# Scratch storage for the weight sums of the paired seven-product MLP in layer 1

A Trainium2 kernel in Tile, reviewed for correctness before it was run.

## The reference

~~~python
import jax, jax.numpy as jnp
from jax import lax
import numpy as np
D_MODEL = 1024
BATCH = 1
SEQ = 1024
DEPTH = 2
DEC_BATCH = 8
DEC_SEQ = 1
PAST_LEN = 8192
PAGE_SIZE = 128
N_MIXERS = 2
N_CONV_LAYERS = (DEPTH + 1) // 2
N_RWKV_LAYERS = DEPTH // 2
N_META = 16
CONV_WIDTH = 31
CONV_BUF = CONV_WIDTH - 1
HEAD_SIZE = 64
N_HEADS = D_MODEL // HEAD_SIZE
D_FF = 4 * D_MODEL
DECAY_LORA = 64
AAA_LORA = 64
GATE_LORA = 128
RMS_EPS = 1e-6
LN_EPS = 1e-5
GN_EPS = 64e-5
L2_EPS = 1e-12
kernel_name = "hybrid_conformer_conv_rwkv7_step"
def _rmsnorm(x, g):
    xf = x.astype(jnp.float32)
    y = xf * lax.rsqrt(jnp.mean(xf * xf, axis=-1, keepdims=True) + RMS_EPS)
    return (y * g.astype(jnp.float32)).astype(x.dtype)
def _conformer_conv(h, buf, w_pw1, b_pw1, w_dw, b_dw, ln_g, ln_b, w_pw2, b_pw2):
    u = h @ w_pw1 + b_pw1
    u = u[..., :D_MODEL] * jax.nn.sigmoid(u[..., D_MODEL:])
    full = jnp.concatenate([buf.astype(u.dtype), u], axis=1)
    c = lax.conv_general_dilated(
        full, w_dw[:, None, :].astype(full.dtype), window_strides=(1,), padding='VALID',
        dimension_numbers=('NWC', 'WIO', 'NWC'), feature_group_count=D_MODEL) + b_dw
    cf = c.astype(jnp.float32)
    mu = jnp.mean(cf, axis=-1, keepdims=True)
    var = jnp.mean(jnp.square(cf - mu), axis=-1, keepdims=True)
    cn = ((cf - mu) * lax.rsqrt(var + LN_EPS) * ln_g.astype(jnp.float32) + ln_b.astype(jnp.float32)).astype(h.dtype)
    out = jax.nn.silu(cn) @ w_pw2 + b_pw2
    return out, full[:, -CONV_BUF:]
def _wkv7_step(S, inp):
    r_t, w_t, k_t, v_t, kk_t, a_t = inp
    sa = jnp.einsum('bhvk,bhk->bhv', S, -kk_t)
    S = (S * w_t[:, :, None, :] + sa[..., None] * (kk_t * a_t)[:, :, None, :]
         + v_t[..., None] * k_t[:, :, None, :])
    y = jnp.einsum('bhvk,bhk->bhv', S, r_t)
    return S, y
def _rwkv7(h, shift_prev, S0, x_mix, w_r, w_k, w_v, w_o, w0, w1, w2, a0, a1, a2,
           g1, g2, k_k, k_a, r_k, gn_g, gn_b):
    B, T, _ = h.shape
    f32 = jnp.float32
    prev = jnp.concatenate([shift_prev[:, None, :].astype(h.dtype), h[:, :-1]], axis=1)
    xx = prev - h
    xr = h + xx * x_mix[0]
    xw = h + xx * x_mix[1]
    xk = h + xx * x_mix[2]
    xv = h + xx * x_mix[3]
    xa = h + xx * x_mix[4]
    xg = h + xx * x_mix[5]
    r = (xr @ w_r).astype(f32)
    k = (xk @ w_k).astype(f32)
    v = (xv @ w_v).astype(f32)
    w_log = -jax.nn.softplus(-(w0 + jnp.tanh(xw @ w1) @ w2).astype(f32)) - 0.5
    decay = jnp.exp(-jnp.exp(w_log))
    a = jax.nn.sigmoid((a0 + (xa @ a1) @ a2).astype(f32))
    g = jax.nn.sigmoid(xg @ g1) @ g2
    hs = (B, T, N_HEADS, HEAD_SIZE)
    kk = (k * k_k.astype(f32)).reshape(hs)
    kk = kk / jnp.maximum(jnp.sqrt(jnp.sum(kk * kk, axis=-1, keepdims=True)), L2_EPS)
    k = k * (1.0 + (a - 1.0) * k_a.astype(f32))
    r, k, v, decay, a = (t.reshape(hs) for t in (r, k, v, decay, a))
    xs = tuple(jnp.moveaxis(t, 1, 0) for t in (r, decay, k, v, kk, a))
    S_final, ys = lax.scan(_wkv7_step, S0.astype(f32), xs)
    y = jnp.moveaxis(ys, 0, 1)
    mu = jnp.mean(y, axis=-1, keepdims=True)
    var = jnp.mean(jnp.square(y - mu), axis=-1, keepdims=True)
    yn = ((y - mu) * lax.rsqrt(var + GN_EPS)).reshape(B, T, D_MODEL)
    yn = yn * gn_g.astype(f32) + gn_b.astype(f32)
    bonus = (jnp.sum(r * k * r_k.astype(f32), axis=-1, keepdims=True) * v).reshape(B, T, D_MODEL)
    out = ((yn + bonus).astype(h.dtype) * g) @ w_o
    return out, h[:, -1], S_final.astype(S0.dtype)
def _sqrelu_mlp(h, w_in, w_out):
    return jnp.square(jax.nn.relu(h @ w_in)) @ w_out
def _trunk(h, conv_bufs, shift_bufs, wkv_states, norm_mix, norm_mlp, norm_final,
           conv_params, rwkv_params, w_mlp_in, w_mlp_out):
    new_conv, new_shift, new_wkv = [], [], []
    for i in range(DEPTH):
        j = i // N_MIXERS
        hn = _rmsnorm(h, norm_mix[i])
        if i % N_MIXERS == 0:
            out, buf = _conformer_conv(hn, conv_bufs[j], *[p[j] for p in conv_params])
            new_conv.append(buf)
        else:
            out, sh, S = _rwkv7(hn, shift_bufs[j], wkv_states[j], *[p[j] for p in rwkv_params])
            new_shift.append(sh)
            new_wkv.append(S)
        h = h + out
        h = h + _sqrelu_mlp(_rmsnorm(h, norm_mlp[i]), w_mlp_in[i], w_mlp_out[i])
    return (_rmsnorm(h, norm_final), jnp.stack(new_conv, 0), jnp.stack(new_shift, 0),
            jnp.stack(new_wkv, 0))
def setup_inputs(seed: int = 0) -> dict:
    key = jax.random.key(seed)
    ks = iter(jax.random.split(key, 64))
    D = D_MODEL
    NC = N_CONV_LAYERS
    NR = N_RWKV_LAYERS
    def nrm(shape, scale):
        return jax.random.normal(next(ks), shape, jnp.float32) * scale
    def uni(shape, lo, hi):
        return jax.random.uniform(next(ks), shape, jnp.float32, lo, hi)
    return {
        "x_prompt": nrm((BATCH, SEQ, D), 1.0),
        "x_sample": nrm((DEC_BATCH, DEC_SEQ, D), 1.0),
        "state_conv": nrm((NC, DEC_BATCH, CONV_BUF, D), 0.5),
        "state_shift": nrm((NR, DEC_BATCH, D), 1.0),
        "state_wkv": nrm((NR, DEC_BATCH, N_HEADS, HEAD_SIZE, HEAD_SIZE), 0.3),
        "meta_tokens": nrm((N_META, D), 1.0),
        "norm_mix": 1.0 + nrm((DEPTH, D), 0.05),
        "norm_mlp": 1.0 + nrm((DEPTH, D), 0.05),
        "norm_final": 1.0 + nrm((D,), 0.05),
        "conv_w_pw1": nrm((NC, D, 2 * D), D ** -0.5),
        "conv_b_pw1": nrm((NC, 2 * D), 0.02),
        "conv_w_dw": nrm((NC, CONV_WIDTH, D), CONV_WIDTH ** -0.5),
        "conv_b_dw": nrm((NC, D), 0.02),
        "conv_ln_g": 1.0 + nrm((NC, D), 0.05),
        "conv_ln_b": nrm((NC, D), 0.02),
        "conv_w_pw2": nrm((NC, D, D), D ** -0.5),
        "conv_b_pw2": nrm((NC, D), 0.02),
        "rwkv_x_mix": uni((NR, 6, D), 0.0, 1.0),
        "rwkv_w_r": nrm((NR, D, D), D ** -0.5),
        "rwkv_w_k": nrm((NR, D, D), D ** -0.5),
        "rwkv_w_v": nrm((NR, D, D), D ** -0.5),
        "rwkv_w_o": nrm((NR, D, D), D ** -0.5),
        "rwkv_w0": uni((NR, D), -3.0, 1.0),
        "rwkv_w1": nrm((NR, D, DECAY_LORA), 0.5 * D ** -0.5),
        "rwkv_w2": nrm((NR, DECAY_LORA, D), 0.5 * DECAY_LORA ** -0.5),
        "rwkv_a0": nrm((NR, D), 0.1),
        "rwkv_a1": nrm((NR, D, AAA_LORA), 0.5 * D ** -0.5),
        "rwkv_a2": nrm((NR, AAA_LORA, D), 0.5 * AAA_LORA ** -0.5),
        "rwkv_g1": nrm((NR, D, GATE_LORA), D ** -0.5),
        "rwkv_g2": nrm((NR, GATE_LORA, D), GATE_LORA ** -0.5),
        "rwkv_k_k": 0.85 + nrm((NR, D), 0.05),
        "rwkv_k_a": 1.0 + nrm((NR, D), 0.05),
        "rwkv_r_k": nrm((NR, N_HEADS, HEAD_SIZE), 0.1),
        "rwkv_gn_g": 1.0 + nrm((NR, D), 0.05),
        "rwkv_gn_b": nrm((NR, D), 0.02),
        "w_mlp_in": nrm((DEPTH, D, D_FF), D ** -0.5),
        "w_mlp_out": nrm((DEPTH, D_FF, D), D_FF ** -0.5),
    }
def reference(x_prompt, x_sample, state_conv, state_shift, state_wkv, meta_tokens,
              norm_mix, norm_mlp, norm_final,
              conv_w_pw1, conv_b_pw1, conv_w_dw, conv_b_dw, conv_ln_g, conv_ln_b,
              conv_w_pw2, conv_b_pw2,
              rwkv_x_mix, rwkv_w_r, rwkv_w_k, rwkv_w_v, rwkv_w_o, rwkv_w0, rwkv_w1, rwkv_w2,
              rwkv_a0, rwkv_a1, rwkv_a2, rwkv_g1, rwkv_g2, rwkv_k_k, rwkv_k_a, rwkv_r_k,
              rwkv_gn_g, rwkv_gn_b,
              w_mlp_in, w_mlp_out):
    conv_params = (conv_w_pw1, conv_b_pw1, conv_w_dw, conv_b_dw, conv_ln_g, conv_ln_b,
                   conv_w_pw2, conv_b_pw2)
    rwkv_params = (rwkv_x_mix, rwkv_w_r, rwkv_w_k, rwkv_w_v, rwkv_w_o, rwkv_w0, rwkv_w1, rwkv_w2,
                   rwkv_a0, rwkv_a1, rwkv_a2, rwkv_g1, rwkv_g2, rwkv_k_k, rwkv_k_a, rwkv_r_k,
                   rwkv_gn_g, rwkv_gn_b)
    B = x_prompt.shape[0]
    dt = x_prompt.dtype
    meta = jnp.broadcast_to(meta_tokens[None].astype(dt), (B, N_META, D_MODEL))
    hp = jnp.concatenate([meta, x_prompt], axis=1)
    zero_conv = jnp.zeros((N_CONV_LAYERS, B, CONV_BUF, D_MODEL), dt)
    zero_shift = jnp.zeros((N_RWKV_LAYERS, B, D_MODEL), dt)
    zero_wkv = jnp.zeros((N_RWKV_LAYERS, B, N_HEADS, HEAD_SIZE, HEAD_SIZE), state_wkv.dtype)
    yp, conv_prompt, shift_prompt, wkv_prompt = _trunk(
        hp, zero_conv, zero_shift, zero_wkv, norm_mix, norm_mlp, norm_final,
        conv_params, rwkv_params, w_mlp_in, w_mlp_out)
    y_prompt = yp[:, N_META:]
    y_sample, conv_sample, shift_sample, wkv_sample = _trunk(
        x_sample, state_conv, state_shift, state_wkv, norm_mix, norm_mlp, norm_final,
        conv_params, rwkv_params, w_mlp_in, w_mlp_out)
    return (y_prompt, y_sample, conv_prompt, shift_prompt, wkv_prompt,
            conv_sample, shift_sample, wkv_sample)
_drawn_inputs = setup_inputs
def setup_inputs(seed=0):
    import zlib
    import numpy as np
    out = dict(_drawn_inputs(seed))
    spreads = {}
    factors = {'conv_b_pw1': 2.681, 'conv_ln_b': 3.063, 'rwkv_gn_g': 3.55, 'rwkv_gn_b': 8.0}
    for name, (base, spread) in spreads.items():
        noise = np.random.default_rng([zlib.crc32(name.encode()), seed]).standard_normal(out[name].shape)
        drawn = base * np.exp(spread * noise) if base else spread * noise
        out[name] = __import__('jax').numpy.asarray(drawn.astype(out[name].dtype))
    for name, factor in factors.items():
        out[name] = (out[name] * factor).astype(out[name].dtype)
    return out
~~~

## The kernel before

This version deadlocked:

~~~text
DeadlockException: Deadlock detected!
Tile wo1_0_1_raw_25383 (needed by I-25384, InstDMACopy from kernel.py::127) is waiting for a slot of tag 'raw' of pool 'wrawd' (bufs=5); all of that tag's slots are held by wi1_0_raw_24890, wi1_1_raw_24892, wi1_2_raw_24903, wi1_3_raw_24905, wo1_0_0_raw_25309.
Tile swlo_24886 (needed by I-24907, InstTensorTensor from kernel.py::1668) is waiting for a slot of tag 'wlo' of pool 'wsps' (bufs=1); all of that tag's slots are held by swlo_24885.
Tile swhi_24883 (needed by I-24897, InstTensorTensor from kernel.py::1671) is waiting for a slot of tag 'whi' of pool 'wsps' (bufs=1); all of that tag's slots are held by swhi_24884.
Tile wi1_0_4_hi_25209 (needed by I-25211, InstTensorCopy from kernel.py::185) is waiting for a slot of tag 'whi' of pool 'wspf' (bufs=4); all of that tag's slots are held by wi1_0_1_hi_25087, wi1_0_2_hi_25125, wi1_0_6_hi_25173, wi1_0_7_hi_24898.
If the tiles on a line above must be live at the same time, raise bufs= for their tag or give some of them another tag.
  line 1803, in kernel: with tile.TileContext(nc, schedule_with_timeline_sim=True) as tc:
~~~

Parts that the change does not touch are left out, as marked.

~~~python
from contextlib import ExitStack, nullcontext
from itertools import chain, cycle
import concourse.bass as bass
import concourse.tile as tile
from concourse import mybir
from concourse.masks import make_identity
F32 = mybir.dt.float32
F32R = mybir.dt.float32r
BF16 = mybir.dt.bfloat16
AF = mybir.ActivationFunctionType
ALU = mybir.AluOpType
AX = mybir.AxisListType
PSUM = bass.MemoryType.PSUM
P = 128
D = 1024
KT = D // P
DFF = 4096
META = 16
SEQ = 1024
DEC = 8
NP_TOK = META + SEQ
T = NP_TOK + DEC
CW = 31
CB = CW - 1
HS = 64
NCH = 1 + SEQ // HS
# ... lines 27 to 30 left out
CHUNKS = [(1, 4), (5, 4), (9, 4), (13, 4)]
N2 = 352
G2 = [(16, 328), (344, 352), (696, 352)]
DECAY_SCALE = 0.6065306597126334
RMS_EPS = 1e-6
LN_EPS = 1e-5
GN_EPS = 64e-5
L2_EPS = 1e-12
HALF = [slice(0, HS), slice(HS, P)]
def hybrid_step(tc, x_prompt, x_sample, state_conv, state_shift, state_wkv, meta_tokens,
# ... lines 41 to 50 left out
    with ctx:
        def pool(stack, name, bufs, **kw):
            return stack.enter_context(tc.tile_pool(name=name, bufs=bufs, reuse_waits="tile", **kw))
        consts = pool(ctx, "consts", 1)
        ident = consts.tile([P, P], F32, name="ident")
        make_identity(nc, ident)
        ones_d = consts.tile([P, P], F32, name="ones_d")
        nc.vector.memset(ones_d, 1.0 / D)
        eps_t = consts.tile([P, 4], F32, name="eps_t")
# ... lines 60 to 63 left out
        d_x2 = dram.tile([P, KT, G0[2][1]], F32, name="d_x2")
        d_h = dram.tile([P, KT, T], F32, name="d_h")
        d_hn = dram.tile([P, KT, T], F32, name="d_hn")
        d_ab = dram.tile([NCH, P, KT, 2, 2 * HS], F32, name="d_ab")
        d_v = dram.tile([NCH * HS, D], F32, name="d_v")
        d_bv = dram.tile([P, KT, T], F32, name="d_bv")
        d_g = dram.tile([P, KT, T], F32, name="d_g")
        d_y = dram.tile([DEC, D], F32, name="d_y")
        d_z = dram.tile([P, KT, T], F32, name="d_z")
        d_n = dram.tile([NCH, KT, P, 32], F32, name="d_n")
        d_p = dram.tile([NCH, KT, P, 32], F32, name="d_p")
        d_dec = dram.tile([6, DEC, D], F32, name="d_dec")
        d_lr = dram.tile([P, KT, 2, P], F32, name="d_lr")
# ... lines 77 to 102 left out
        pvec = consts.tile([P, ntile * P], F32, name="pvec")
# ... lines 104 to 112 left out
        def stat(name, tag, bufs, w=None):
            return cur["stat"].tile([P, w or cur["n"]], F32, name=name, tag=tag, bufs=bufs)
# ... lines 115 to 119 left out
        kept_place = tc.keep_in_program_order
        def split(hi, lo, src, eng_lo):
            nc.scalar.copy(hi, src)
            return eng_lo.tensor_sub(lo, src, hi.bitcast(F32))
        def load_raw(src, shape, name):
            a, b = shape
            raw = cur["raw"].tile([P, 8 * P], F32, name=f"{name}_raw", tag="raw")
            nc.sync.dma_start(raw[:, :a * b].rearrange("p (a b) -> p a b", a=a), src)
            return raw
        def load_w(src, shape, name, eng_lo, tag="w", raw=None, keep=False):
# ... lines 130 to 132 left out
            if "slot" in cur:
                hi, lo = cur["slot"](name)
            else:
                nb = cur["bufs"][tag]
                hi = cur["wsp"].tile([P, 8 * P], F32R, name=f"{name}_hi", tag=tag + "h", bufs=nb)
                lo = cur["wsp"].tile([P, 8 * P], F32R, name=f"{name}_lo", tag=tag + "l", bufs=nb)
            cast = nc.scalar.copy(hi[:, :a * b], raw[:, :a * b])
            if keep:
                kept_place(cast)
            step = 2 * P if eng_lo is nc.gpsimd else a * b
            for c in range(0, a * b, step):
                cs = slice(c, min(c + step, a * b))
                eng_lo.tensor_sub(lo[:, cs], raw[:, cs], hi[:, cs].bitcast(F32))
            v = lambda t: t[:, :a * b].rearrange("p (a b) -> p a b", a=a)
            return v(hi), v(lo)
        def col_src(w, m):
            return w[:, m * P:(m + 1) * P].rearrange("(k p) c -> p k c", p=P)
# ... lines 150 to 164 left out
        UK = KT // 2
        def bank(name, tag="mm"):
            return cur[tag].tile([P, 512], F32, name=name, tag=tag)
# ... lines 168 to 174 left out
        def block_of(w, k):
            hi, lo = w[k // UK] if isinstance(w, list) else w
            k = k % UK if isinstance(w, list) else k
            return hi[:, k, :], lo[:, k, :]
        def unit(src, name, keep=False):
            if not cur.get("pair"):
                cur["pair"] = [t[:, i * UK * P:(i + 1) * UK * P] for t in cur["slot"](name) for i in range(2)]
            hi, lo = cur["pair"].pop(0), cur["pair"].pop(len(cur["pair"]) // 2)
            a, b = src.shape[1:]
            hv, lv = (t.rearrange("p (a b) -> p a b", a=a) for t in (hi, lo))
            cast = nc.scalar.copy(hv, src)
            if keep:
# ... lines 187 to 193 left out
        def new_acts(pl, name, nmax):
            return [[pl.tile([P, nmax], F32R, name=f"{name}_{q}{k}", tag=f"act{q}{k}") for k in range(KT)] for q in "hl"]
        def new_act(pl, name, nmax, tag="act"):
            return (pl.tile([P, KT, nmax], F32R, name=f"{name}_h", tag=f"{tag}h"),
                    pl.tile([P, KT, nmax], F32R, name=f"{name}_l", tag=f"{tag}l"))
        def tt(name, tag):
            return cur["tmp"].tile([P, cur["n"]], F32, name=name, tag=tag)
# ... lines 201 to 244 left out
        def mlp_in(pl, hv, n, layer, name, sums):
# ... lines 246 to 253 left out
            for k in range(KT):
                g = vec("norm_mlp", layer * KT + k)
                hi, lo = tile_of(ah, k), tile_of(al, k)
                nc.scalar.activation(hi[:, :n], hv[:, k, :], AF.Copy, scale=g)
                nc.vector.scalar_tensor_tensor(lo[:, :n], hv[:, k, :], g, hi[:, :n].bitcast(F32),
                                               op0=ALU.mult, op1=ALU.subtract)
            return ah, al, rs
# ... lines 261 to 280 left out
        MLP_POINTS = 6 * DFF // P
        MLP2_POINTS = 11 * DFF // P
        HP = 0
        HA = 0
        HR = 0
        def mlp(layer, groups, lag, eng_w, eng_h, fill=None, done=None):
# ... lines 287 to 296 left out
            def inp(j, w, group):
                gn, hv, n, ah, al, rs, hid_pool = group
                if j % 2 == 0:
                    hid[gn, j // 2] = [hid_pool.tile([P, 2, cur["wide"]], F32R, name=f"h{q}{layer}{gn}_{j}", tag=f"h{q}") for q in "hl"]
# ... lines 301 to 349 left out
        with ExitStack() as l0:
# ... lines 351 to 360 left out
            wdw = upool.tile([P, KT, CW], F32, name="wdw")
            u = [upool.tile([P, KT, CB + N0], F32, name=f"u{g}") for g in range(3)]
            udec = upool.tile([P, KT, DEC], F32, name="udec")
# ... lines 364 to 367 left out
            def segments(g):
                c0, n = G0[g]
                out = []
                for c in range(0, n, P):
# ... lines 372 to 374 left out
                    if a < META:
                        parts.append((0, meta_tokens[a:META, :]))
                    lo, hi = max(a, META), min(b, NP_TOK)
                    if hi > lo:
                        parts.append((lo - a, x_prompt[0, lo - META:hi - META, :]))
                    if b > NP_TOK:
                        parts.append((NP_TOK - a, x_sample.rearrange("b t d -> (b t) d")))
                    out.append((c, w, parts))
                return out
            def load_x(pl, g):
                tiles = []
                for i, (c, w, parts) in enumerate(segments(g)):
                    xt = pl.tile([P, D], F32, name=f"xt{g}_{i}", tag="xt")
                    for r0, src in parts:
                        nc.sync.dma_start(xt[r0:r0 + src.shape[0], :], src)
                    junk = pl.tile([P, D], BF16, name=f"xj{g}_{i}", tag="xj", bufs=1)
# ... lines 391 to 399 left out
            def stage_vecs(i):
                st = cur["raw"].tile([P, D], F32, name=f"stg{i}", tag="raw")[:, :P]
# ... lines 402 to 410 left out
            def load_dw():
                wst = cur["raw"].tile([P, D], F32, name="wst", tag="raw")[:CW, :]
# ... lines 413 to 469 left out
            def conv(g):
                n, ug = prompt_of(g), u[g]
                for pair in range(0, KT, 2):
                    ms = (pair, pair + 1)
                    acc = {m: psc.tile([P, 512], F32, name=f"cv{g}_{m}", tag="cv") for m in ms}
# ... lines 475 to 492 left out
            def conv_dec(c, c_col):
                sd = [decp.tile([P, D], F32, name=f"sdec{i}", tag="st", bufs=2)[:4 * CB, :] for i in range(2)]
# ... lines 495 to 497 left out
                for m in range(KT):
                    win = decp.tile([P, DEC, CW], F32, name=f"win{m}", tag="win")
# ... lines 500 to 507 left out
                    rd = decp.tile([P, DEC], F32, name=f"rd{m}", tag="rd")
# ... lines 509 to 511 left out
            def conv_states():
                st = decp.tile([P, D], F32, name="cst", tag="st", bufs=2)
                sdn = decp.tile([P, D], F32, name="csd", tag="st", bufs=2)
# ... lines 515 to 530 left out
            MW = 6
            CV = 0
            CV0 = 0
            LN = 0
# ... lines 535 to 595 left out
            def post(g):
                c0, n = G0[g]
                if g == 2:
                    h[g] = residp[(g + 1) % 2].tile([P, KT, N0], F32, name=f"h0_{g}", tag="h")
# ... lines 600 to 619 left out
            with ExitStack() as s:
                TX = 32
                EARLY = 1
                xin = pool(s, "xin", 3)
                fill, rest = filler(8 * KT, ([ranked(CV0, conv(0)), ranked(CV0, ln_silu(0))], EARLY * (15 * KT // 2 + 2 + 2 * MW + KT)))
                for g in range(2):
                    h[g] = residp[(g + 1) % 2].tile([P, KT, N0], F32, name=f"h0_{g}", tag="h")
# ... lines 627 to 650 left out
                zt = xin.tile([P, D], F32, name="zt", tag="xt")[:, :KT * HS].rearrange("p (k t) -> p k t", k=KT)
# ... lines 652 to 656 left out
                own, prev = (xin.tile([P, D], F32, name=f"lr{s_}", tag="xt").rearrange("p (k c) -> p k c", k=KT) for s_ in "op")
# ... lines 658 to 675 left out
        m_ar = masks.tile([P, 2 * HS], F32, name="m_ar")
# ... lines 677 to 681 left out
        def block_ind(w, name, view):
            nb = P // w
            t = masks.tile([P, nb], F32, name=name)
# ... lines 685 to 688 left out
            q = masks.tile([P, v.shape[1]], F32, name=name + "q")
# ... lines 690 to 692 left out
        nmask = masks.tile([P, 32], F32, name="nmask")
# ... lines 694 to 706 left out
        NH = 2 * KT
        row = masks.tile([P, 32], F32, name="row")
# ... lines 709 to 717 left out
        half = masks.tile([P, 2 * KT], F32, name="half")
# ... lines 719 to 721 left out
        wc = masks.tile([P, KT, NCH], F32, name="wc")
        ddec = masks.tile([P, KT, 6, DEC], F32, name="ddec")
        negs = masks.tile([P, 2 * KT], F32, name="negs")
# ... lines 725 to 727 left out
        omka = masks.tile([P, KT], F32, name="omka")
# ... lines 729 to 733 left out
        hsum = lorap.tile([P, P], F32, name="hsum")
# ... lines 735 to 737 left out
        hsel = lorap.tile([P, 4 * KT + 2 * (KT - 1)], F32, name="hsel")
# ... lines 739 to 744 left out
        hspread = lorap.tile([P, NH, HS], F32R, name="hspread")
        nc.vector.tensor_copy(hspread, r_head.unsqueeze(2).broadcast_to([P, NH, HS]))
        pr = pool(ld, "pr", 1)
        lwa = lorap.tile([P, N1], F32, name="lwa")
        def second(parts, name):
            raw = lorap.tile([P, D], F32, name=name)
# ... lines 751 to 756 left out
        sst = cur["raw"].tile([P, D], F32, name="sst", tag="raw")
        nc.scalar.dma_start(sst[:DEC, :], state_shift[0])
        sps = lorap.tile([P, KT, DEC], F32, name="sps")
# ... lines 760 to 764 left out
        def shift_out(hx, npr):
            so = cur["raw"].tile([P, D], F32, name="so", tag="raw")
# ... lines 767 to 773 left out
        def prepare(g):
# ... lines 775 to 777 left out
            hx = hnp.tile([P, KT, 1 + N1], F32, name=nm("hx"), tag="hx")
# ... lines 779 to 784 left out
            xx = hnp.tile([P, KT, N1], F32, name=nm("xx"), tag="xx")
            def mix(i, k):
                t = mixp.tile([P, N1], F32, name=nm("mx", i, k), tag="mx")
# ... lines 788 to 824 left out
        def keys(g, fill):
# ... lines 826 to 836 left out
            for p in range(KT):
                yield
                ps = proj(next(wrkv), act, n, nm("k", p), fill)
                k_ = kept[g, p] = pr.tile([P, N1], F32, name=nm("st", p), tag="st", bufs=KT + 1)
# ... lines 841 to 843 left out
                sq = pr.tile([P, N1], F32, name=nm("sq", p), tag="rk", bufs=3)
# ... lines 845 to 848 left out
            r16, low = (lorap.tile([P, N1 // 4], F32, name=nm("r16" + q), tag="lf", bufs=2)[:, :w] for q in "fl")
            high = lorap.tile([P, N1 // 4], F32R, name=nm("r16h"), tag="lh")[:, :w]
            norm[g] = lorap.tile([P, N1], F32R, name=nm("r16"), tag="r16", bufs=2)[:, :n]
# ... lines 852 to 861 left out
        def mixer_in(g, tick):
# ... lines 863 to 867 left out
            smask = hnp.tile([P, N1], F32, name=nm("smask"), tag="smask")
# ... lines 869 to 876 left out
            HK = KT // 2
            def narrow_w(name, srcs):
                out = []
                for q, src in enumerate(srcs):
                    raw = wide.tile([P, 4 * P], F32, name=nm(name, q) + "_raw", tag="wide")
# ... lines 882 to 896 left out
            lg = lorap.tile([P, N1], F32, name=nm("lg"), tag="lg")
# ... lines 898 to 911 left out
            def t_(name, p, tag=None, bufs=1):
                return pr.tile([P, N1], F32, name=nm(name, p), tag=tag or name, bufs=bufs)
# ... lines 914 to 931 left out
            def finish(p, rk, ab, vv):
                def trace(fill):
# ... lines 934 to 941 left out
                    vt = pr.tile([P, 2, P], F32, name=nm("vt", p), tag="vt")
# ... lines 943 to 948 left out
                    if g == 0:
                        vm = pr.tile([P, 1, P], F32, name=nm("vm", p), tag="vm")
                        nc.scalar.copy(vm[:META, 0], pv_[:META, 2 * P:3 * P])
                        nc.scalar.dma_start(d_v[:META, fs_], vm[:META, 0])
                    n32 = pr.tile([P, 5, 32], F32, name=nm("n32", p), tag="n32")
# ... lines 954 to 988 left out
            for p in range(KT):
# ... lines 990 to 992 left out
                rk2 = pr.tile([P, 2, N1], F32, name=nm("rk2", p), tag="rk2", bufs=2)
# ... lines 994 to 1005 left out
                wa = pr.tile([P, 3, N1], F32, name=nm("wa", p), tag="wa", bufs=2)
# ... lines 1007 to 1031 left out
                ex = pr.tile([P, 5, HS + 1], F32, name=nm("ex", p), tag="ex")
# ... lines 1033 to 1047 left out
                ab = pr.tile([P, 5, 4, HS], F32, name=nm("ab", p), tag="ab", bufs=2)
# ... lines 1049 to 1082 left out
        for name, shape in (("sv", [P, KT, 2, HS]), ("uv", [P, KT, 2, HS])):
            st[name] = wk.tile(shape, F32, name=name)
        for q in range(2):
            nc.gpsimd.memset(st["sv"][HALF[q], :, q, :], 0.0)
        xas = [wk.tile([P, KT, 2, P], F32, name=f"xa{i}") for i in range(2)]
# ... lines 1088 to 1090 left out
        def inverses(c, n):
            B = n * 32
            blocks = lambda d: d[c:c + n].rearrange("c k (e s) t -> (c k e) s t", s=32)
            ni = wk.tile([P, 32, 32], F32, name=f"ni{c}", tag="ni")[:B]
# ... lines 1095 to 1103 left out
            for j in range(top - 2, 0, -1):
                wd = top - 1 - j
                o = aside if aside is not None else wk.tile([P, 256], F32, name=f"tt{c}_{j}", tag="tt")[:B]
# ... lines 1107 to 1117 left out
        RW = [4.0, 2.4, 3.12, 5.0, 5.0, 1.28, 3.12, 0.8, 3.0]
        w_ = lambda shape, name, c, tag=None, bufs=1: wk.tile(shape, F32, name=f"{name}{c}", tag=tag or name, bufs=bufs)
        n_ = lambda shape, name, c, tag=None, bufs=1: wn.tile(shape, F32, name=f"{name}{c}", tag=tag or name, bufs=bufs)
        kv = lambda t: t.rearrange("p (k v) -> p k v", k=KT)
        flat = lambda t: t.rearrange("p k t -> p (k t)")
        Q = [slice(32 * i, 32 * i + 32) for i in range(4)]
# ... lines 1124 to 1164 left out
        HOLD = 8
# ... lines 1166 to 1173 left out
        def chunk(c):
# ... lines 1175 to 1210 left out
            wend = wc[:, :, c:c + 1]
            sw = w_([P, KT, HS], "sw", c)
            for q in range(2):
                nc.gpsimd.tensor_mul(sw[HALF[q]], sv[HALF[q], :, q, :], wend[HALF[q]].broadcast_to([HS, KT, HS]))
            _, pv = quads("po", up, lambda i, p: gg[Q[i], p, :], lambda i, p: p32[Q[i], p, :])
            for i in (0, 2):
# ... lines 1217 to 1247 left out
            if c + 1 < NCH:
                for q in range(2):
                    nc.vector.tensor_add(sv[HALF[q], :, q, :], fs[HALF[q]], sw[HALF[q]])
            else:
                nc.vector.tensor_add(fs, fs, sw)
                yield RW[7] + 3
                fo = w_([P, KT, HS], "fo", c, "sw")
                pt = bank("pfs", "w")
                for p in range(KT):
# ... lines 1257 to 1265 left out
        CHUNK_WAIT = sum(RW)
# ... lines 1267 to 1269 left out
        RC = 0
        RE = 0
        NG = 0
        FN = 0
        PP = 0
# ... lines 1275 to 1290 left out
        def decode_step():
            with ExitStack() as s:
# ... lines 1293 to 1302 left out
                dq = dk.tile([P, 6, HS], F32, name="dq")
                nc.scalar.dma_start(dq, d_dec.rearrange("i b (h c) -> (b h) i c", c=HS))
                yield 12
                sa = dk.tile([P, HS], F32, name="sa")
                yd = dk.tile([P, HS], F32, name="yd")
                HV = HS // 16
# ... lines 1309 to 1311 left out
                for hv in range(HS // HV):
                    vs = slice(hv * HV, (hv + 1) * HV)
                    S = rows(dk.tile([P, HV * HS], F32, name=f"Sdec{hv}", tag="S", bufs=2))
# ... lines 1315 to 1331 left out
        def norm_gate():
            KH = KT // 2
# ... lines 1334 to 1416 left out
        PACE = [0, 1.4, 1.3, 2.4]
# ... lines 1418 to 1437 left out
        with ExitStack() as l1:
            open_tmp(l1, N2, "2", 3, False)
            rings = [pool(l1, f"wsp{i}", 1) for i in "fs"]
            actp = pool(l1, "actp1", 1)
            cur["stat"] = pool(l1, "stat2", 1)
# ... lines 1443 to 1445 left out
            def slot(name):
                i = cur["ring"][cur["turn"] % len(cur["ring"])]
                cur["turn"] += 1
                return [rings[i].tile([P, 8 * P], F32R, name=f"{name}_{q}", tag="w" + q, bufs=(4, 1)[i]) for q in ("hi", "lo")]
            cur["slot"] = slot
            hl = {}
            NGA, FA, FB, INV = 180, 1.5, 40, 24
            def load_h(g, residp, wide):
                lo, n = G2[g]
                hl[g] = residp.tile([P, KT, wide], F32, name=f"h1_{g}", tag="h")
                nc.sync.dma_start(hl[g][:, :, :n], d_h[:, :, lo:lo + n])
            def load_z(g, actp, after=lambda: None):
# ... lines 1458 to 1460 left out
                for p in range(0, KT, per):
                    t = cur["raw"].tile([P, 8 * P], F32, name=f"zr{g}{p}", tag="raw")
# ... lines 1463 to 1488 left out
            def final(g, two="w"):
# ... lines 1490 to 1513 left out
                for j, i in enumerate(starts):
# ... lines 1515 to 1517 left out
                    ot = cur["raw"].tile([P, D], F32, name=f"ot{g}_{i}", tag="raw")
# ... lines 1519 to 1521 left out
                            nc.tensor.transpose(pt[:w, q * P:(q + 1) * P], hv[:, hf * 4 + q, i:i + w], ident)
                        cs = slice(hf * 512, (hf + 1) * 512)
                        if hf:
                            nc.scalar.activation(ot[:w, cs], pt[:w, :], AF.Copy, scale=ss[:w, j:j + 1])
                        else:
                            nc.vector.tensor_scalar(ot[:w, cs], pt[:w, :], ss[:w, j:j + 1], None, op0=ALU.mult)
                    if np_:
                        nc.sync.dma_start(o_y_prompt[0, c:c + np_, :], ot[:np_, :])
                    if np_ < w:
                        nc.sync.dma_start(o_y_sample.rearrange("b t d -> (b t) d"), ot[np_:w, :])
                    yield 5
            def until(last):
                while st["done"] < last:
                    with tc.high_priority(offset=RE):
                        invert()
                        wait = next(rec)
                    yield (next(ng, None) or 1) if wait is None else wait
            def sums_of(g, tag=None):
                n = G2[g][1]
                return square_sums(n, f"m1{g}", lambda k: cur["tmp"].tile([P, cur["n"]], F32, name=f"sq{g}_{k}", tag="t2")[:, :n],
                                   (nc.gpsimd, nc.vector), tag=tag)
            def group(g, actp, hidp, sums):
                n = G2[g][1]
                hv = hl[g][:, :, :n]
                return (g, hv, n, *mlp_in(actp, hv, n, 1, f"m1{g}", sums), hidp)
            DL, DN, NL = 74, 96, 16
            wide, right = max(n for lo, n in G2[1:]), dict(side="right")
            def next_h():
                lw.close()
                residp2 = pool(l1, "resid2", 2, **right)
                for g in (1, 2):
                    load_h(g, residp2, wide)
                yield 1
            def late_start(n):
                for _ in range(n):
                    yield 1
            fill, rest = filler(2 * KT + MLP_POINTS,
                                ([until(NCH - 1), next_h()], FA * CHUNK_WAIT * (NCH - 1 - st["done"]) + INV),
                                ([late_start(DL), decode_step()], DL + DN), ([late_start(NL), norms_to(NCH)], NGA + NL))
            add, sums = sums_of(0)
            with in_order():
                load_h(0, residp, cur["wide"])
                mixer_out(0, actp, fill, add)
                mlp(1, [group(0, actp, hidp, sums)], 2, nc.gpsimd, nc.vector, fill)
                for _ in rest:
                    pass
            cur["wide"] = wide
            actp2, hidp2 = pool(l1, "actp2", 1, **right), pool(l1, "hidp2", 2, **right)
            combp = pool(l1, "combp", 1)
            cur["turn"] = 0
            G, HID = (2, 1), {1: hidp, 2: hidp2}
            n = wide
            f32_of, hi_lo = {}, {}
            def normed(g, sums):
                ps = mean_bcast(sums, n, f"m1{g}")
                rs = stat(f"sd_m1{g}", "sd", 1)
                nc.scalar.activation(rs[:, :n], ps[:, :n], AF.Sqrt, bias=eps_t[:, 0:1])
                nc.vector.reciprocal(ps[:, :n], rs[:, :n])
                tiles = [HID[g].tile([P, 2, wide], F32, name=f"nf{g}_{i}", tag="h" + "hl"[i % 2]) for i in range(KT // 2)]
                f32_of[g] = [tiles[k // 2][:, k % 2, :n] for k in range(KT)]
                return lambda k: nc.vector.scalar_tensor_tensor(f32_of[g][k], hl[g][:, k, :n], vec("norm_mlp", KT + k), ps[:, :n],
                                                                op0=ALU.mult, op1=ALU.mult)
            def parted(q, k, src, eng):
                hi, lo = (t[k] for t in hi_lo[q])
                split(hi, lo, src, eng)
            def later_half(sums):
                norm1 = normed(1, sums)
                acts = new_acts(actp, "b2", wide)
                hi_lo["7"], hi_lo["3"] = ([t[i * UK:(i + 1) * UK] for t in acts] for i in range(2))
                for k in range(UK):
                    yield 1
                    norm1(k)
                    norm1(UK + k)
                    t3 = tt(f"t3_{k}", "t1")[:, :n]
                    nc.vector.tensor_sub(t3, f32_of[1][UK + k], f32_of[1][k])
                    parted("7", k, t3, nc.vector)
                    yield 1
                    parted("3", k, f32_of[1][UK + k], nc.vector)
            LEAD = 3
            adds = {}
            fill, rest = filler(3 * KT, ([late_start(4), final(0)], FB + 4))
            fills = {1: fill, 2: fill}
            with in_order():
                for g in (1, 2):
                    adds[g] = sums_of(g, ("rsm", 2) if g == 2 else None)
                ws = {}
                zs = {1: load_z(1, actp, lambda: ws.update({0: wo_block(0, "")}))}
                for m in (1, 2):
                    ws[m] = wo_block(m, "")
                for m in range(KT + LEAD):
                    if m < KT:
                        if m + 3 < KT:
                            ws[m + 3] = wo_block(m + 3, "")
                        wo_product(1, m, ws[m], zs[1], fills[1], adds[1][0])
                    if m == 0:
                        zs[2] = load_z(2, actp2)
                    if m == KT - 1:
                        for _ in rest:
                            pass
                        fills[2], rest = filler(2 * LEAD + 2, ([late_start(1), later_half(adds[1][1])], 2 * UK + 1))
                    if m >= LEAD:
                        wo_product(2, m - LEAD, ws.pop(m - LEAD), zs[2], fills[2], adds[2][0])
                for _ in rest:
                    pass
            sums = adds[2][1]
            lps.close()
            for tag, bufs in (("mm", 3), ("x", 1), ("V", 2), ("Z", 1), ("X", 1)):
                cur[tag] = pool(l1, f"pair{tag}", bufs, space=PSUM)
            def first_half(sums):
                norm2 = normed(2, sums)
                acts = new_acts(actp2, "b1", wide)
                hi_lo["1"], hi_lo["2"] = ([t[i * UK:(i + 1) * UK] for t in acts] for i in range(2))
                six = residp.tile([P, KT, wide], F32R, name="t2", tag="h")
                hi_lo["6"] = [[six[:, i * UK + k, :] for k in range(UK)] for i in range(2)]
                spare = [("ey", 3), ("eq", 1), ("ebv", 1), ("egt", 2)]
                five = [wn.tile([P, KT * HS], F32R, name=f"t1_{tag}{i}", tag=tag, bufs=b)[:, :n] for tag, b in spare for i in range(b)]
                five += [combp.tile([P, wide], F32R, name="t1_7")]
                four = [combp.tile([P, wide], F32R, name=f"t4_{i}") for i in range(KT)]
                hi_lo["5"], hi_lo["4"] = ([t[:UK], t[UK:]] for t in (five, four))
                a, b = f32_of[1], f32_of[2]
                for i in range(2):
                    for k in range(UK):
                        norm2(i * UK + k)
                        parted("12"[i], k, b[i * UK + k], nc.vector)
                for k in range(UK):
                    nc.vector.tensor_sub(a[k], a[k], b[k])
                    nc.vector.tensor_sub(a[UK + k], a[UK + k], a[k])
                    parted("6", k, a[UK + k], nc.vector)
                for k in range(UK):
                    nc.vector.tensor_sub(b[UK + k], b[UK + k], a[UK + k])
                    parted("4", k, b[UK + k], nc.gpsimd)
                for k in range(UK):
                    parted("5", k, a[k], nc.gpsimd)
            w_in, w_out = w_mlp_in[1], w_mlp_out[1]
            NS = DFF // (2 * P)
            raws, sums_w, hid, held = {}, {}, {}, {}
            spare = [rings[1].tile([P, 8 * P], F32, name=f"sw{q}", tag="w" + q)[:, i * UK * P:(i + 1) * UK * P] for q in ("hi", "lo") for i in range(2)]
            spare.append(combp.tile([P, UK * P], F32, name="sw"))
            mixed = cycle([t.rearrange("p (k c) -> p k c", k=UK) for t in spare])
            def weight(s, q):
                if s not in raws:
                    raws[s] = [blocks_of(load_raw(col_src(w_in, 2 * s + i), (KT, P), f"wi1_{2 * s + i}")) for i in range(2)]
                    (a11, a12), (a21, a22) = ((r[:, :UK], r[:, UK:]) for r in raws[s])
                    order = (4, 1, 2) if s == 0 else (1, 2, 4)
                    made = {i: next(mixed) for i in order}
                    s1, s2, s4 = (made[i] for i in (1, 2, 4))
                    nc.vector.tensor_add(s1, a21, a22)
                    nc.vector.tensor_sub(a21, a11, a21)
                    nc.vector.tensor_sub(s2, s1, a11)
                    nc.vector.tensor_sub(s4, a12, s2)
                    sums_w[s] = {"1": a11, "2": a12, "3": s4, "4": a22, "5": s1, "6": s2, "7": a21}
                return unit(sums_w[s][q], f"wi1_{s}_{q}")
            def evict(s, i, g, c):
                if (g, s) not in hid:
                    hid[g, s] = [HID[g].tile([P, 2, wide], F32R, name=f"h{q}1{g}_{s}", tag=f"h{q}") for q in "hl"]
                hh, hl_ = hid[g, s]
                split(hh[:, i, :n], hl_[:, i, :n], c, nc.vector)
            def squared(c):
                nc.scalar.activation(c, c, AF.Relu)
                nc.scalar.activation(c, c, AF.Square)
            def snap(name, ps, tags=None):
                t = (stat(name, *tags) if tags else tt(name, "t2"))[:, :n]
                nc.scalar.copy(t, ps)
                return t
            def landed(s, q, early):
                ps = held[s, bank_of(q, early)]
                if q in "17" or early and q == "3":
                    tags = {"7": (f"acc{s}", 1), "3": ("rsm", 2)}.get(q) if early else None
                    held[s, {"1": "m1", "7": "z1", "3": "y3"}[q]] = snap(f"s{q}_{s}", ps, tags)
                    return
                if q == "6":
                    held[s, "u2"] = snap(f"s{q}_{s}", ps)
                    return
                g, i = {"2": (0, 0), "4": (0, 1), "5": (1, 1), "3": (1, 0)}[q]
                if q == "3":
                    squared(ps)
                    evict(s, i, G[g], ps)
                    return
                c = tt(f"c{s}_{q}", "t1")[:, :n] if q == "5" else ps
                nc.vector.tensor_add(c, ps, held.pop((s, {"2": "m1", "4": "u2", "5": "z1"}[q])))
                squared(c)
                evict(s, i, G[g], c)
                if (s, "y3") in held and q == "5":
                    nc.vector.tensor_add(ps, ps, held.pop((s, "y3")))
                    squared(ps)
                    evict(s, 0, G[1], ps)
            def bank_of(q, early):
                return "Y" if early and q == "3" else {"2": "X", "7": "Z", "4": "Z"}.get(q, "V")
            def product(q, *sets, early=False):
                ws = [weight(s, q) for s in sets]
                tag = bank_of(q, early)
                first = tag == "Y" or q in "127"
                if first:
                    for s in sets:
                        held[s, tag] = bank(f"{tag}{s}", "mm" if tag == "Y" or early and s and tag != "V" else tag)[:, :n]
                for k in range(UK):
                    for s, w in zip(sets, ws):
                        mm3(held[s, tag], block_of([w], k), [t[k][:, :n] for t in hi_lo[q]], first and k == 0, k == UK - 1, not first)
                for s in sets:
                    landed(s, q, early)
            def out_weight(s, u):
                if (s, u // 2) not in raws:
                    src = w_out[2 * s * P:(2 * s + 2) * P, u * 2 * P:(u + 2) * 2 * P].rearrange("(j p) c -> p j c", p=P)
                    raws[s, u // 2] = load_raw(src, (2, 4 * P), f"wo1_{s}_{u // 2}").rearrange("p (a b) -> p a b", a=2)
                return unit(raws[s, u // 2][:, :, u % 2 * 2 * P:(u % 2 + 1) * 2 * P], f"wo1_{s}_{u}")
            def out(s, m, g, w):
                hh, hl_ = hid[g, s]
                ps = bank(f"out1_{s}_{g}_{m}")
                for j in range(2):
                    c = slice(m % 2 * P, (m % 2 + 1) * P)
                    mm3(ps[:, :n], [part[:, j, c] for part in w], (hh[:, j, :n], hl_[:, j, :n]), j == 0, j == 1)
                nc.vector.tensor_add(hl[g][:, m, :n], hl[g][:, m, :n], ps[:, :n])
            def outs(s):
                for u in range(KT // 2):
                    w = out_weight(s, u)
                    for g in G:
                        for m in (2 * u, 2 * u + 1):
                            out(s, m, g, w)
                            yield
            def take(it, count):
                for _ in range(count):
                    next(it, None)
            ORDER, LAST = "1762543", "1276453"
            MID, END = (0, 2, 3, 3, 3, 3, 2), (0, 0, 2, 4, 5, 5, 0)
            with in_order():
                product("7", 0, 1, early=True)
                first_half(sums)
                for q in "3126":
                    product(q, 0, 1, early=True)
                for q in "45":
                    product(q, 0, 1)
                pend = outs(0)
                take(pend, 2 * KT)
                pend = outs(1)
                for s in range(2, NS - 1):
                    for q, o in zip(ORDER, MID):
                        product(q, s)
                        take(pend, o)
                    take(pend, 2 * KT)
                    pend = outs(s)
                s = NS - 1
                ws = []
                for q, o in zip(LAST, END):
                    if q == "3":
                        take(pend, 2 * KT)
                        ws = [out_weight(s, u) for u in range(KT // 2)]
                        for m in range(5):
                            out(s, m, G[0], ws[m // 2])
                    product(q, s)
                    take(pend, o)
                for m in range(5, KT):
                    out(s, m, G[0], ws[m // 2])
                fill, rest = filler(KT, ([final(G[0], "mm")], 24))
                for m in range(KT):
                    out(s, m, G[1], ws[m // 2])
                    fill()
            for it in (rest, final(G[1], "V")):
                for _ in it:
                    pass
_INS = ['x_prompt', 'x_sample', 'state_conv', 'state_shift', 'state_wkv', 'meta_tokens',
        'norm_mix', 'norm_mlp', 'norm_final', 'conv_w_pw1', 'conv_b_pw1', 'conv_w_dw', 'conv_b_dw',
        'conv_ln_g', 'conv_ln_b', 'conv_w_pw2', 'conv_b_pw2', 'rwkv_x_mix', 'rwkv_w_r', 'rwkv_w_k',
        'rwkv_w_v', 'rwkv_w_o', 'rwkv_w0', 'rwkv_w1', 'rwkv_w2', 'rwkv_a0', 'rwkv_a1', 'rwkv_a2',
        'rwkv_g1', 'rwkv_g2', 'rwkv_k_k', 'rwkv_k_a', 'rwkv_r_k', 'rwkv_gn_g', 'rwkv_gn_b',
        'w_mlp_in', 'w_mlp_out']
_OUTS = [((1, 1024, 1024), 'float32'), ((8, 1, 1024), 'float32'), ((1, 1, 30, 1024), 'float32'),
         ((1, 1, 1024), 'float32'), ((1, 1, 16, 64, 64), 'float32'), ((1, 8, 30, 1024), 'float32'),
         ((1, 8, 1024), 'float32'), ((1, 8, 16, 64, 64), 'float32')]
def kernel(**inputs):
    import numpy as _np
    import concourse.bacc as _bacc
    from concourse.bass_utils import run_bass_kernel_spmd as _run
    nc = _bacc.Bacc("TRN2", target_bir_lowering=False, num_devices=1)
    arrays, args = {}, []
    for name in _INS:
        a = _np.ascontiguousarray(inputs[name])
        arrays[f"in_{name}_dram"] = a
        args.append(nc.dram_tensor(f"in_{name}_dram", a.shape, mybir.dt.from_np(a.dtype), kind="ExternalInput").ap())
    for i, (shape, dtype) in enumerate(_OUTS):
        dt = mybir.dt.from_np(_np.dtype(dtype))
        args.append(nc.dram_tensor(f"out_{i}_dram", shape, dt, kind="ExternalOutput").ap())
# ... lines 1803 to 1807 left out
~~~

## The change

The second layer's MLP handles token groups 1 and 2 together, using a Winograd-style seven-product scheme. Each pair of weight column blocks therefore needs three extra sums: `s1`, `s2` and `s4`. The change takes one full-width tile per tag (`whi`, `wlo`) from the single-slot ring `rings[1]` and cuts each into two halves. With the half-width tile from `combp`, `mixed` then rotates over five buffers, and no tag needs more than one live scratch tile.

~~~diff
--- before.py
+++ after.py
@@ -1654,9 +1654,10 @@
                     parted("5", k, a[k], nc.gpsimd)
             w_in, w_out = w_mlp_in[1], w_mlp_out[1]
             NS = DFF // (2 * P)
             raws, sums_w, hid, held = {}, {}, {}, {}
-            spare = [rings[1].tile([P, 8 * P], F32, name=f"sw{q}", tag="w" + q)[:, i * UK * P:(i + 1) * UK * P] for q in ("hi", "lo") for i in range(2)]
+            spare = [rings[1].tile([P, 8 * P], F32, name=f"sw{q}", tag="w" + q) for q in ("hi", "lo")]
+            spare = [t[:, i * UK * P:(i + 1) * UK * P] for t in spare for i in range(2)]
             spare.append(combp.tile([P, UK * P], F32, name="sw"))
             mixed = cycle([t.rearrange("p (k c) -> p k c", k=UK) for t in spare])
             def weight(s, q):
                 if s not in raws:
~~~

## The check

The check is the build for the chip, then a run in the instruction-level simulator with its race detector on. The run must end, and the outputs must be finite and agree with the reference within bounds. The ways it can end:

A. it passes
B. a data race: two accesses to the same memory (SBUF, PSUM or DRAM) that nothing orders, a PSUM bank conflict among them
C. a semaphore race: a wait that different increments can meet, or an increment or clear that is not ordered with a wait and can change what the wait sees
D. deadlock or hang: instructions wait on each other for ever, whether the build finds the cycle, the simulator stops, or the run times out
E. NaN or inf turns up in an output or on the way
F. wrong values: finite, but they differ from the reference by more than the check allows
G. a read of memory that was never written or still holds another tile's data, or an access out of bounds
H. the build refuses the kernel: no space, an operand or instruction that the hardware rules do not allow, or a check of the builder such as low-precision accumulation
I. the chip stops the program with an error

## The review, before the run

**Scratch tiles against their own slots.** The old list made four tiles, two each for `whi` and `wlo`, in a pool with `bufs=1`. The tool named those waits: `swhi_24883` behind `swhi_24884`, and `swlo_24886` behind `swlo_24885`. The new list makes one tile per tag, so these two waits are gone. The comprehension order gives hi0, hi1, lo0, lo1, and `sw` makes five.

**Rotation of `mixed`.** Each s takes three of the five buffers.
- s=0 takes buffers 0, 1, 2.
- s=1 takes 3, 4, 0.
- s=2 takes 1, 2, 3.

Buffer 0 holds `s4` of s=0, read by product "3". The s=1 call overwrites it inside `product("7", 0, 1)`, while `weight(0, "3")` is traced only later. The view in `sums_w[0]["3"]` would then be read after being overwritten, unless the order prevents it. For s=0, `order = (4, 1, 2)` gives buffer 0 to `s4`. For s=1, `(1, 2, 4)` gives `s1` buffer 3, `s2` buffer 4 and `s4` buffer 0. So `s4` of s=1 overwrites `s4` of s=0 unless the s=0 cast for "3" was traced first, and it was not. That is a second suspicion, about values (F).

**Who else allocates from `rings[1]`.** `slot` picks `rings[cur["ring"][cur["turn"] % len(cur["ring"])]]` with the same tags, `"w" + q`. The scratch tiles are written until the last s, so they hold the only `whi` and `wlo` slots for the whole phase. Any `unit` whose turn lands on ring 1 waits for ever. The visible code resets `cur["turn"] = 0` before the phase and never reassigns `cur["ring"]`. Its setting is on omitted lines.

The earlier deadlock message helps here. `wspf` held products 7, 1, 2 and 6, and product 4 was waiting. Program order is 7, 3, 1, 2, 6, 4. Product 3 was blocked because its `s4` had no slot. Tiles of one tag are first written in code order, so 1, 2 and 6 could not overtake 3 in `wspf`. Product 3's pair therefore probably belongs to `wsps`.

A ring of (0,0,0,0,1), matching `bufs=(4, 1)[i]`, fits exactly:
- Eight `wo_block` slots use turns 0 to 7.
- Product 7 is turn 8, ring 0.
- Product 3 is turn 9, ring 1.
- Products 1, 2, 6 and 4 are turns 10 to 13, ring 0.
- Product 5 is turn 14, ring 1.

After the change, `wi1_0_3` then waits for the slot held by the scratch tile. The scratch tile's later writes come after product 3. That is a cycle, and the build finds it.

**Raw tiles.** Four `wi1` tiles plus `wo1_0_0` fill the five slots. `wo1_0_1` waits only for one of these five to be released, so this line of the old message was a consequence.

**Checked and sound.**
- PSUM: mm 3 + x 1 + V 2 + Z 1 + X 1 = 8 banks.
- Algebra: U2 = P1+P6, C22 = U2+P5+P7, C12 = U2+P5+P3. T4 is formed negated, so adding product 4 is right.
- `unit` pops hi0/lo0 and then hi1/lo1, so two units share one slot.
- Half widths: `UK * P` = 512 columns, inside `8 * P` = 1024.
- F32 scratch is copied into F32R tiles before any matmul.
- Ordering between halves follows Tile's access tracking. No manual semaphore is touched.

**Least trust:** `spare` living in `rings[1]` while `slot` may still hand out ring 1. If the ring were only 0, the overwrite of buffer 0 remains to be feared.

Chances: A 0.16, B 0.02, C 0.01, D 0.65, E 0.01, F 0.11, G 0.02, H 0.02, I 0.00.

Forecast: D.

## The result

The version deadlocked.

~~~text
DeadlockException: Deadlock detected!
Tile wi1_0_3_hi_25047 (needed by I-25049, InstTensorCopy from kernel.py::185) is waiting for a slot of tag 'whi' of pool 'wsps' (bufs=1); all of that tag's slots are held by swhi_24883.
Tile wo1_0_0_hi_25309 (needed by I-25311, InstTensorCopy from kernel.py::185) is waiting for a slot of tag 'whi' of pool 'wspf' (bufs=4); all of that tag's slots are held by wi1_0_1_hi_25085, wi1_0_2_hi_25123, wi1_0_4_hi_25207, wi1_0_6_hi_25171.
Tile wo1_1_1_raw_25642 (needed by I-25643, InstDMACopy from kernel.py::127) is waiting for a slot of tag 'raw' of pool 'wrawd' (bufs=5); all of that tag's slots are held by wi1_4_raw_25455, wi1_5_raw_25457, wo1_0_0_raw_25307, wo1_0_1_raw_25381, wo1_1_0_raw_25501.
If the tiles on a line above must be live at the same time, raise bufs= for their tag or give some of them another tag.
  line 1804, in kernel: with tile.TileContext(nc, schedule_with_timeline_sim=True) as tc:
~~~

## The repair

A later version passed the same check. Against the failing version:

~~~diff
--- before.py
+++ after.py
@@ -1562,19 +1562,19 @@
             with in_order():
                 load_h(0, residp, cur["wide"])
                 mixer_out(0, actp, fill, add)
                 mlp(1, [group(0, actp, hidp, sums)], 2, nc.gpsimd, nc.vector, fill)
                 for _ in rest:
                     pass
             cur["wide"] = wide
             actp2, hidp2 = pool(l1, "actp2", 1, **right), pool(l1, "hidp2", 2, **right)
             combp = pool(l1, "combp", 1)
-            cur["turn"] = 0
+            cur["ring"] = (0,)
             G, HID = (2, 1), {1: hidp, 2: hidp2}
             n = wide
             f32_of, hi_lo = {}, {}
             def normed(g, sums):
                 ps = mean_bcast(sums, n, f"m1{g}")
                 rs = stat(f"sd_m1{g}", "sd", 1)
                 nc.scalar.activation(rs[:, :n], ps[:, :n], AF.Sqrt, bias=eps_t[:, 0:1])
                 nc.vector.reciprocal(ps[:, :n], rs[:, :n])
                 tiles = [HID[g].tile([P, 2, wide], F32, name=f"nf{g}_{i}", tag="h" + "hl"[i % 2]) for i in range(KT // 2)]
@@ -1648,19 +1648,19 @@
                     nc.vector.tensor_sub(a[UK + k], a[UK + k], a[k])
                     parted("6", k, a[UK + k], nc.vector)
                 for k in range(UK):
                     nc.vector.tensor_sub(b[UK + k], b[UK + k], a[UK + k])
                     parted("4", k, b[UK + k], nc.gpsimd)
                 for k in range(UK):
                     parted("5", k, a[k], nc.gpsimd)
             w_in, w_out = w_mlp_in[1], w_mlp_out[1]
             NS = DFF // (2 * P)
-            raws, sums_w, hid, held = {}, {}, {}, {}
+            raws, sums_w, hid, held, ahead = {}, {}, {}, {}, {}
             spare = [rings[1].tile([P, 8 * P], F32, name=f"sw{q}", tag="w" + q) for q in ("hi", "lo")]
             spare = [t[:, i * UK * P:(i + 1) * UK * P] for t in spare for i in range(2)]
             spare.append(combp.tile([P, UK * P], F32, name="sw"))
             mixed = cycle([t.rearrange("p (k c) -> p k c", k=UK) for t in spare])
             def weight(s, q):
                 if s not in raws:
                     raws[s] = [blocks_of(load_raw(col_src(w_in, 2 * s + i), (KT, P), f"wi1_{2 * s + i}")) for i in range(2)]
                     (a11, a12), (a21, a22) = ((r[:, :UK], r[:, UK:]) for r in raws[s])
                     order = (4, 1, 2) if s == 0 else (1, 2, 4)
@@ -1703,19 +1703,19 @@
                 squared(c)
                 evict(s, i, G[g], c)
                 if (s, "y3") in held and q == "5":
                     nc.vector.tensor_add(ps, ps, held.pop((s, "y3")))
                     squared(ps)
                     evict(s, 0, G[1], ps)
             def bank_of(q, early):
                 return "Y" if early and q == "3" else {"2": "X", "7": "Z", "4": "Z"}.get(q, "V")
             def product(q, *sets, early=False):
-                ws = [weight(s, q) for s in sets]
+                ws = [ahead.pop((s, q), None) or weight(s, q) for s in sets]
                 tag = bank_of(q, early)
                 first = tag == "Y" or q in "127"
                 if first:
                     for s in sets:
                         held[s, tag] = bank(f"{tag}{s}", "mm" if tag == "Y" or early and s and tag != "V" else tag)[:, :n]
                 for k in range(UK):
                     for s, w in zip(sets, ws):
                         mm3(held[s, tag], block_of([w], k), [t[k][:, :n] for t in hi_lo[q]], first and k == 0, k == UK - 1, not first)
                 for s in sets:
@@ -1739,18 +1739,20 @@
                         for m in (2 * u, 2 * u + 1):
                             out(s, m, g, w)
                             yield
             def take(it, count):
                 for _ in range(count):
                     next(it, None)
             ORDER, LAST = "1762543", "1276453"
             MID, END = (0, 2, 3, 3, 3, 3, 2), (0, 0, 2, 4, 5, 5, 0)
             with in_order():
+                for s in range(2):
+                    ahead.update({(s, q): weight(s, q) for q in "73"})
                 product("7", 0, 1, early=True)
                 first_half(sums)
                 for q in "3126":
                     product(q, 0, 1, early=True)
                 for q in "45":
                     product(q, 0, 1)
                 pend = outs(0)
                 take(pend, 2 * KT)
                 pend = outs(1)
~~~

## Which parts matter

Each of these was run through the same check:

- only the part of the repair at lines 1571 to 1571 (from `cur["turn"] = 0`) of the failing version: gave wrong values ("output 0 (1, 1024, 1024): relative error 1.650e-01 (under 2e-2 is asked for); farthest at (0, 445, 46): -1.3267951011657715 for 0.40722137689590454 / output 1 (8, 1, 1024): relative error 2.174e-06 (under 2e-2 is asked for); farthest at (6, 0, 272): 1.9112889766693115 for 1.9112762212753296 / output 2 (1, 1, 30, 1024): relative error 2.048e-06 (under 2e-2 is asked for); farthest at (0, 0, 19, 12): 2.377436876296997 for 2.3774514198303223")
- only the part of the repair at lines 1657 to 1657 (from `raws, sums_w, hid, held = {}, {}, {}, {}`) of the failing version: deadlocked, as before
- the repair without its part at lines 1571 to 1571 (from `cur["turn"] = 0`) of the failing version: deadlocked, as before
- the repair without its part at lines 1712 to 1712 (from `ws = [weight(s, q) for s in sets]`) of the failing version: gave wrong values ("output 0 (1, 1024, 1024): relative error 1.650e-01 (under 2e-2 is asked for); farthest at (0, 445, 46): -1.3267951011657715 for 0.40722137689590454 / output 1 (8, 1, 1024): relative error 2.174e-06 (under 2e-2 is asked for); farthest at (6, 0, 272): 1.9112889766693115 for 1.9112762212753296 / output 2 (1, 1, 30, 1024): relative error 2.048e-06 (under 2e-2 is asked for); farthest at (0, 0, 19, 12): 2.377436876296997 for 2.3774514198303223")
- the repair without its part at lines 1748 to 1748 (from `product("7", 0, 1, early=True)`) of the failing version: gave wrong values ("output 0 (1, 1024, 1024): relative error 1.650e-01 (under 2e-2 is asked for); farthest at (0, 445, 46): -1.3267951011657715 for 0.40722137689590454 / output 1 (8, 1, 1024): relative error 2.174e-06 (under 2e-2 is asked for); farthest at (6, 0, 272): 1.9112889766693115 for 1.9112762212753296 / output 2 (1, 1, 30, 1024): relative error 2.048e-06 (under 2e-2 is asked for); farthest at (0, 0, 19, 12): 2.377436876296997 for 2.3774514198303223")

## Why

**The cycle.** The scratch tiles live in `rings[1]`, pool `wsps`, one slot per tag: `rings[1].tile([P, 8 * P], F32, name=f"sw{q}", tag="w" + q)`. `slot` uses the same pool and tags for weight pairs: `rings[i].tile(..., tag="w" + q, bufs=(4, 1)[i])`.

In code order the holder comes first. `product("7", 0, 1, early=True)` calls `weight(0, "7")`, which draws three of the five buffers:
- With `order = (4, 1, 2)`, `s4` gets buffer 0 and `s1` gets buffer 1, the two halves of `swhi`.
- `s2` gets buffer 2, the first half of `swlo`.

The first write into `swhi` gives it the only `whi` slot of `wsps`.

The waiter comes later. `product("3", 0, 1, early=True)` calls `weight(0, "3")`, and `unit` asks for a pair named `wi1_0_3`. The first write is line 185, `cast = nc.scalar.copy(hv, src)`. Its `src` is `sums_w[0]["3"]`, which is `s4`, which lies in `swhi`. The copy needs a slot that is freed only after every access to `swhi`, and the copy is one of those accesses. The cycle therefore closes on one instruction. Besides, `mixed` returns to `swhi` as late as s = 15, since 3·15 mod 5 = 0.

**The other two lines follow.** `wo1_0_0_hi` comes after products 1, 2, 6 and 4, which hold the four `wspf` slots. Their matmuls are traced behind product 3 under `in_order()`. That TensorE keeps this order is inferred, as the definition is left out. `wo1_1_1_raw` is traced after its five holders. One of them, `wo1_0_0_raw`, cannot be released before the stuck `wo1_0_0` cast has read it.

The value of `cur["ring"]` is not printed. The pattern (0, 0, 0, 0, 1) with eight `wo_block` slots puts 7, 3, 1, 2, 6, 4, 5 and `wo1_0_0` on turns 8 to 15. That agrees with both tool messages.

**A second fault lay behind it.** s = 0 and s = 1 need six sums, and there are five buffers. s = 1 takes buffers 3, 4, 0, so its `s4` overwrites that of s = 0 inside `product("7", 0, 1)`. Only afterwards does `weight(0, "3")` read buffer 0. Product 3 of s = 0 then uses the weights of s = 1. Product 3 feeds `(1, 0)`, the first hidden block of group 1, which covers tokens 344 to 695. The run with only the ring change fits: its worst element, prompt row 445, is token 461. `y_sample`, which lies in group 2, agrees to 2.174e-06.

**The repair.**
- `cur["ring"] = (0,)` removes the deadlock: no weight pair goes to `wsps` any more, so the scratch may hold it throughout. Without this part the repair still deadlocks; alone it gives wrong values.
- Dropping `cur["turn"] = 0` is incidental, since any turn modulo 1 is 0.
- The `ahead.update(...)` loop traces `weight(0, "7")` and `weight(0, "3")` before anything of s = 1, so `s4` is cast before it is overwritten. `ahead.pop((s, q), None) or weight(s, q)` makes `product` use those casts. Leaving out either part brings back the same 1.650e-01.
- Adding `ahead` to the dictionaries only declares the name, and alone it still deadlocks. The repair without that line was not run.

Both are cures: the cycle and the early overwrite are gone. The `ahead` lines have nothing to do with the deadlock.

## On a chip

The deadlock is raised while the kernel is built, so this version yields no program to harm a chip. By the code, the overwrite of `s4` is an error in the written order and would be wrong on a chip too; only the check's runs show it, and no chip run is shown.

## The review in hindsight

The forecast was right. The deciding step was asking who else allocates from `rings[1]`, then counting turns to put product 3 on turn 9. The tool's line about `wi1_0_3_hi` held off by `swhi_24883` confirms that product 3's pair fell to `wsps`.

The review closed the cycle by the long way: "The scratch tile's later writes come after product 3". A shorter one was visible. With `s4` in buffer 0, the copy into `wi1_0_3_hi` reads the very tile whose slot it wants.

There is one real flaw in the weighing. The review worked out that `s4` of s=1 overwrites `s4` of s=0 "unless the s=0 cast for "3" was traced first, and it was not". That is a complete proof of wrong values from printed lines, yet it was called "a second suspicion" and A was given 0.16 against 0.11 for F. If the build had succeeded, F was all but certain, and the run with only the ring change shows it. A should have been close to nothing.

## What to carry to other kernels

When scratch tiles are placed in a pool and tag that a rotating allocator also uses, removing the scratch tiles' waits on each other is not enough: list every other `tile()` with that tag and check that none is first written while the scratch holds all of that tag's slots and is still to be read or written. A copy whose source holds the only slot its destination can take deadlocks by itself. When buffers are handed out by `cycle`, count the values live at once in trace order, here six sums over five buffers. A deadlock can hide such an overwrite until it is cleared.
